# A change to a kernel

A Trainium2 kernel in raw Bass. Each change is traced through the code before it is run; then its result is given, and at the end why.

## The inputs

From the reference program:

~~~python
D_MODEL = 1024
BATCH = 1
SEQ = 256
DEPTH = 1
CTX_LEN = 256
GRID_W = 64
EPS = 1e-6
N_MOD = 9
D_FF = 2816
M_HEADS = 4
M_HD = 128
M_W = M_HEADS * M_HD
CONV_W = 3
CHUNK = 128
POOL_WINDOWS = (2, 4, 8, 16)
POOL_GROUPS = len(POOL_WINDOWS)
POOL_W = 512
POOL_GW = POOL_W // POOL_GROUPS
MIX_W = M_W + POOL_W
M_COLS = 3 * M_W + 4 * M_HEADS
IN_COLS = M_COLS + POOL_W
DEPTH_2 = 2
CHUNK_2 = 64
Q_BLOCK = 128
N_BRANCHES = 3
BRANCH_WIDTH = 512
SB_HEADS = 8
SB_HEAD_DIM = BRANCH_WIDTH // SB_HEADS
CONV_CHANNELS = BRANCH_WIDTH
CONV_WIDTH = 31
GLA_HEADS = 4
GLA_KEY_DIM = BRANCH_WIDTH // 2
GLA_VALUE_DIM = BRANCH_WIDTH
GLA_HEAD_K = GLA_KEY_DIM // GLA_HEADS
GLA_HEAD_V = GLA_VALUE_DIM // GLA_HEADS
GLA_GATE_RANK = 16
GLA_GATE_TAU = 16.0
NORM_EPS = 1e-6
IN_WIDTHS = (
    BRANCH_WIDTH, BRANCH_WIDTH, BRANCH_WIDTH,
    2 * CONV_CHANNELS,
    GLA_KEY_DIM, GLA_KEY_DIM, GLA_VALUE_DIM,
    GLA_VALUE_DIM,
    GLA_GATE_RANK,
    N_BRANCHES * D_MODEL,
)
def setup_inputs(seed=0):
    out = dict(first_inputs(seed))
    for name, value in second_inputs(seed + 1).items():
        if name != "x":
            out[name + "_2"] = value
    return out
def setup_inputs(seed=0):
    import zlib
    import numpy as np
    out = dict(_drawn_inputs(seed))
    spreads = {}
    factors = {'conv_b': 3.141,
     'i_bias': 6.059,
     'head_norm': 2.898,
     'conv_ln_b_2': 5.466,
     'gla_b_alpha_2': 8.0}
    for name, (base, spread) in spreads.items():
        noise = np.random.default_rng([zlib.crc32(name.encode()), seed]).standard_normal(out[name].shape)
        drawn = base * np.exp(spread * noise) if base else spread * noise
        out[name] = __import__('jax').numpy.asarray(drawn.astype(out[name].dtype))
    for name, factor in factors.items():
        out[name] = (out[name] * factor).astype(out[name].dtype)
    return out
~~~

## The kernel

This version passes the check below. Parts that the changes do not touch are left out, as marked.

~~~python
from contextlib import ExitStack
import numpy as np
import concourse.bass as bass
from concourse import mybir
F32 = mybir.dt.float32
F32R = mybir.dt.float32r
ALU = mybir.AluOpType
ACT = mybir.ActivationFunctionType
AX = mybir.AxisListType.X
D, T, FF = 1024, 256, 2816
EPS = 1e-6
NEG = -1e30
NRAW, NSPL = 4, 23
TAIL, LEAD = 7, 7
HALF_H = 22528
OPENED = (0, 1, 2, 3, 5, 4)
CV = {}
# ... lines 18 to 20 left out
    CV[_name] = _at
# ... lines 22 to 25 left out
def constants():
# ... lines 27 to 47 left out
    pm = np.zeros((4, 256, 256))
    for g, win in enumerate((2, 4, 8, 16)):
        lo, hi = win // 2, win - 1 - win // 2
        def mean(size):
# ... lines 52 to 54 left out
        pm[g] = (np.kron(mean(4), mean(64)) - np.eye(256)).T
# ... lines 56 to 61 left out
NG = 11
MODS = (0, 2, 1, 3, 4, 5, 6, 7, 8, 9, 12, 13, 10, 11, 14, 15, 16, 17)
EARLY, MIDDLE, LATE = 10, 14, (3, 5)
# ... lines 65 to 69 left out
class Tables:
    def __init__(self, I):
        self.I = I
        self.units, self.subs, self.spent = [], [], []
        self.bank, self.uses, self.turn = {}, [0] * 8, 0
        self.first, self.inner, self.open, self.hidden = {}, 0, None, 2 * NG
        self.raw_value, self.raw_total, self.subs_through = [], [0] * NRAW, []
        self.mod_units, self.mod_read = {}, {}
        self.slot, self.due, self.before, self.holder = [], [], [], [None] * NSPL
        self.ring, self.guard, self.once = range(4), {}, set()
        self.walk()
    def place(self):
# ... lines 82 to 84 left out
        if s in self.guard:
            kind, key, due, _ = self.guard.pop(s)
# ... lines 87 to 99 left out
    def widen(self, slots, kind, key, at=None, once=False):
        at = len(self.subs) if at is None else at
        for s in slots:
            if kind == "bank":
                b, n = self.bank[key]
                self.guard[s] = (b, n + 1, at, at - 0.5)
            else:
                self.guard[s] = (kind, key, key + 2 if kind == "spent" else at, key + 0.5 if kind == "spent" else at - 0.5)
            if once:
                self.once.add(s)
        self.ring = [*self.ring, *slots]
    def take(self, *key, bank=None):
        b = self.turn % 8 if bank is None else bank
        self.bank[key] = (b, self.uses[b])
        self.uses[b] += 1
        if bank is None:
            self.turn += 1
# ... lines 117 to 125 left out
    def product(self, key, banks, loads):
        for i in range(banks):
            self.take(*key, i)
        self.first[key] = q0 = len(self.subs)
        loads()
        for q in range(q0, len(self.subs) - 1):
            self.inner += 1
            self.spent.append((None, self.inner))
        b, n = self.bank[(*key, banks - 1)]
        self.spent.append((b, n + 1))
# ... lines 136 to 138 left out
    def cols(self, w, c, width):
# ... lines 140 to 144 left out
    def mod(self, nb):
        self.take("mod", nb)
        self.mod_units[nb] = len(self.units)
        for kh in range(2):
            self.mod_read[len(self.units)] = (nb, kh, len(self.mod_units))
            self.unit([(slice(0, 2048), 4, self.I["w_mod"][kh * 512:kh * 512 + 512, nb * 512:nb * 512 + 512].rearrange("(k p) n -> p k n", p=128))], 0, 0)
        self.settle()
        self.open = nb
    def settle(self):
        if self.open is not None:
            for s in range(mod_banks(self.open)):
                self.take("mod2", self.open, s)
            self.open = None
    def shape(self, *key):
        for half in range(2):
            self.take(*key, half)
# ... lines 161 to 178 left out
    def ffn(self, f, wg, wu, wd, ahead):
        late = [MODS[n] for n in (16, 17)]
# ... lines 181 to 203 left out
    def walk(self):
        I = self.I
# ... lines 206 to 227 left out
        self.widen((9,), "hidden", 2 * NG)
# ... lines 229 to 238 stand in the diff
            self.ffn(2 + 2 * l, I["ffn1_w_gate_2"][l], I["ffn1_w_up_2"][l], I["ffn1_w_down_2"][l], ("shm", l, 0))
            self.mixer(l)
            self.ffn(3 + 2 * l, I["ffn2_w_gate_2"][l], I["ffn2_w_up_2"][l], I["ffn2_w_down_2"][l], ("sh", 4, 0) if l == 0 else None)
    def out_product(self):
        q0 = self.first["wo1", 0] = len(self.subs)
# ... lines 244 to 249 stand in the diff
        for n in range(8):
            if n in (5, 7):
                b, v = self.bank["wo1", n // 6, 1]
# ... lines 253 to 257 left out
        for at in range(0, 22, 4):
# ... lines 259 to 284 left out
    def latent(self):
# ... lines 286 to 295 left out
        self.mod(MODS[MIDDLE])
        for h in range(4):
            self.take("qk", h)
# ... lines 299 to 324 stand in the diff
        gate = lambda c: put(f"gate{c}", 2, 4112 + 512 * c, 512)
        n = 0
        def steps(count):
# ... lines 328 to 379 left out
class Memory:
    def __init__(self, nc, stack, I, out):
        self.nc, self.I, self.out = nc, I, out
# ... lines 383 to 386 left out
        self.full = [sem(f"bank_full{i}") for i in range(8)]
        self.free = [sem(f"bank_free{i}") for i in range(8)]
# ... lines 389 to 392 left out
        self.ld_cols, self.ld_ident, self.ld_x, self.ld_ctx, self.ld_sel = (sem(f"ld_{n}") for n in ("cols", "ident", "x", "ctx", "sel"))
        self.ld_gp, self.ld_gate, self.ld_ml, self.ld_mlm, self.ld_pm, self.ld_post, self.ld_mix = (
            sem(f"ld_{n}") for n in ("gp", "gate", "ml", "mlm", "pm", "post", "mix"))
        self.ld_bmod = [sem(f"ld_bmod{i}") for i in range(2)]
        self.c_silu, self.mod_half = sem("c_silu_done"), sem("mod_half_read")
        self.hid_done, self.lf_log, self.st_end, self.st_exp, self.po_dve, self.po_act, self.to_done = (
            sem(n) for n in ("hidden_done", "lf_log_done", "state_end_done", "state_exp_done", "po_dve_done", "po_act_done", "to_done"))
        self.conv1, self.u_done, self.qt_done, self.kv_done, self.e_done, self.qs_done = (
            sem(n) for n in ("conv1_done", "u_done", "qt_done", "kv_done", "e_exp_done", "qs_done"))
# ... lines 402 to 414 left out
    def at(self, off, name, shape, dt=F32):
        size = (4 * int(np.prod(shape[1:])) + 31) // 32 * 32
        assert off + size <= self.high, (name, off, size, self.high)
        return self.nc.alloc_sbuf_tensor_at(name, shape, dt, offset=off), off + size
    def place(self):
# ... lines 420 to 430 left out
        self.cols, o = self.at(o, "cols", [128, NCOL])
        self.stats, o = self.at(o, "stats", [128, 24, 8])
        self.fullb, xt = self.at(o, "full", [128, 2, 512])
        self.xTh, o = self.at(xt, "xTh", [128, 8, 256], F32R)
        self.xTl, mid = self.at(o, "xTl", [128, 8, 256], F32R)
# ... lines 436 to 454 left out
        gate = xt + 45056
        self.split_slot(7, gate + 4096)
        self.split_slot(8, gate + 12288)
        self.gate, rest = self.at(gate, "gate", [128, 6, 2, 512])
# ... lines 459 to 507 left out
        self.Rx, o = self.at(o, "Rx", [64, 7, 256])
        self.pm, o = self.at(self.h, "pm", [128, 4, 2, 256])
        self.uPx, o = self.at(o, "uPx", [128, 4, 258])
        self.vax, o = self.at(o, "vax", [128, 2, 4, 129])
        self.og, o = self.at(o, "og", [128, 2, 512])
# ... lines 513 to 517 left out
        self.yT, o = self.at(o, "yT", [128, 2, 512])
# ... lines 519 to 522 left out
        self.pu, o = self.at(o, "pu", [128, 2, 512])
        self.qT1, o = self.at(o, "qT1", [128, 4, 256])
        assert o <= self.top
        self.Mh = self.at(self.h + 8192, "Mh", [128, 2, 512])[0]
# ... lines 527 to 535 left out
        self.wp, o = self.at(o, "wp", [128, 4, 128])
        self.hn, o = self.at(o, "hn", [128, 512])
        self.hst, o = self.at(o, "hst1", [128, 4, 8])
# ... lines 539 to 543 left out
        self.dT = self.at(xt + 12288, "dT", [128, 4, 256])[0]
# ... lines 545 to 576 left out
class Sync:
    def __init__(self, m, e):
        for u, sources in enumerate(m.t.units):
            if u - NRAW in m.t.mod_read:
                nb, half, count = m.t.mod_read[u - NRAW]
# ... lines 582 to 584 left out
                else:
                    e.wait_ge(m.mod_half, count)
# ... lines 587 to 600 left out
class Pool:
    def __init__(self, m, e):
        I, t = m.I, m.t
# ... lines 604 to 607 left out
        for k in range(2, 18):
# ... lines 609 to 617 left out
            if k == 14:
                b, n = t.bank["st", 1, 1, 1]
                e.wait_ge(m.full[b], n + 1)
                e.dma_start(m.wq[:, :, :], I["w_q"].rearrange("h d e -> d h e")).then_inc(m.ld_ml, 16)
                e.dma_start(m.wp[:, :, :], I["pool_w"].rearrange("g c d -> c g d")).then_inc(m.ld_ml, 16)
                e.dma_start(m.selj[:, :, :].rearrange("p j n -> p (j n)"), I["selj"]).then_inc(m.ld_ml, 16)
                e.dma_start(m.hn[:, :], I["head_norm"].partition_broadcast(128)).then_inc(m.ld_ml, 16)
            b, n = t.bank["mod", MODS[k - 2]]
            e.wait_ge(m.free[b], n + 1)
            e.dma_start(m.brow[0:2, k % 2, :], bias(k)).then_inc(m.ld_bmod[k % 2], 16)
            if k == 15:
                e.wait_ge(m.x_new, 8)
                e.dma_start(m.mlm[:, :, :].rearrange("p j n -> p (j n)"), I["mlm"]).then_inc(m.ld_mlm, 16)
                e.dma_start(m.gp[:, 0, :], I["norm_post"][2:3, :].partition_broadcast(128)).then_inc(m.ld_gp, 16)
        e.wait_ge(m.conv1, 8)
        e.wait_ge(m.to_done, 2)
        e.dma_start(m.pm[:, :, :, :].rearrange("p a b c -> p (a b c)"), I["pool"]).then_inc(m.ld_pm, 16)
        new = 2 * (4 + 2 + 2)
        for l in range(2):
            for j in range(3):
                e.wait_ge(m.x_new, new)
# ... lines 639 to 648 left out
class Tensor:
# ... lines 650 to 661 left out
    def bank(self, *key):
        b, n = self.t.bank[key]
        if n:
            self.e.wait_ge(self.m.free[b], n)
        return self.m.psum[b], self.m.full[b]
    def evacuated(self, *key):
        b, n = self.t.bank[key]
        self.e.wait_ge(self.m.free[b], n + 1)
    def mm(self, o, lhsT, rhs, start, stop):
        return self.e.matmul(o, lhsT, rhs, start=start, stop=stop, skip_group_check=True)
# ... lines 672 to 675 left out
    def product(self, keys, xT, n, nsub, kk, width, need, lead=0, tail=0, hooks={}, between={}, each=None, order=None):
# ... lines 677 to 714 left out
    def product_w(self, key, xT, ntok, nsub, kk, width, each=None, between={}, need={}):
        m, e = self.m, self.e
        hi, lo = xT
        q0 = self.t.first[key]
# ... lines 719 to 743 left out
        bank, full = self.bank(*key, half)
# ... lines 745 to 748 left out
    def shape_z(self, key, i):
        m = self.m
        for half in range(2):
            self.nn += 1
            self.e.wait_ge(m.normed, self.nn)
            self.turned(key, half, m.z[:, i % 2, :])
        self.nx += 2
        self.ready[i] = self.nx
# ... lines 757 to 770 left out
    def mod(self):
        m, e = self.m, self.e
        n, nb = self.nmod, MODS[self.nmod]
        u0 = self.t.mod_units[nb]
        if n == 0:
            e.wait_ge(m.c_silu, 1)
        bank, full = self.bank("mod", nb)
        for kh in range(2):
            e.wait_ge(m.raw_in[(u0 + kh) % NRAW], self.t.raw_value[u0 + kh])
            for k in range(4):
                ins = self.mm(bank[32 * k:32 * k + 32, :], m.sct[:, 4 * kh + k, :], m.raw[:, (u0 + kh) % NRAW, k * 512:k * 512 + 512],
                              kh == 0, kh == 1)
            ins.then_inc(full if kh else m.mod_half, 1)
        self.settle()
        self.nmod += 1
    def settle(self):
        if self.nopen == self.nmod:
            return
        m, e = self.m, self.e
        n, nb = self.nopen, MODS[self.nopen]
        self.nopen += 1
        row = m.modr[:, n % 2, :]
        if n == 0:
            e.wait_ge(m.ld_sel, 16)
        self.evacuated("mod", nb)
        if nb // 2 % 3 < 2:
            bank, full = self.bank("mod2", nb, 0)
            for q in range(4):
                ins = self.mm(bank[:, 2 * q:2 * q + 2], row[:, q * 128:q * 128 + 128], m.selm[:, 0:2], q == 0, q == 3)
            ins.then_inc(full, 1)
        else:
            for s in range(mod_banks(nb)):
                bank, full = self.bank("mod2", nb, s)
                self.mm(bank[:, :], m.selm[:, 2 + 128 * s:130 + 128 * s], row, True, True).then_inc(full, 1)
# ... lines 805 to 807 left out
        bank, full = self.bank("turn", f, g, 0)
# ... lines 809 to 815 left out
        bank, full = self.bank("rows", f)
# ... lines 817 to 819 left out
    def ffn(self, f, xT, shape, ahead, lead, tail, spots):
# ... lines 821 to 841 left out
        self.product([("dn", f, 0, 0), ("dn", f, 0, 1)], (hTh, hTl), 2, NG, 2, 512, need, tail=tail,
                     hooks={(1, 2 * NG - tail + spots[1]): ahead} if ahead else {})
    def idle(self, s, i):
        pass
    def hidden(self, f, xT, beside=None, tail=0, hooks={}, between={}):
# ... lines 847 to 859 left out
    def first_block(self):
        m, e = self.m, self.e
        cT, xT = (m.cTh, m.cTl), (m.xTh, m.xTl)
# ... lines 863 to 876 left out
        self.hidden("x", xT, self.beside, 6, {(1, 2 * NG - 6 + 5): lambda: self.shape_z(("sh1", 0), 0)})
# ... lines 878 to 891 stand in the diff
        for n, name in enumerate(("gi", "gf")):
            bank, full = self.bank(name, part)
            self.mm(bank[0:64, 0:256], m.selg[:, n * 64:n * 64 + 64], g16[:, :], True, True).then_inc(full, 1)
    def keys(self, i, u, tile):
        m = self.m
        bank, full = self.bank("kt", i)
# ... lines 898 to 909 left out
    def beside(self, g):
# ... lines 911 to 924 left out
        if g == 6:
            e.wait_ge(m.to_done, 1)
# ... lines 927 to 938 left out
    def latent(self):
        m, e = self.m, self.e
        xT = (m.xTh, m.xTl)
# ... lines 942 to 946 left out
        e.wait_ge(m.ld_ml, 64)
        for h in range(4):
            bank, full = self.bank("qk", h)
            e.wait_ge(m.u_done, 4 + h + 1)
            self.mm(bank[:, 0:256], m.wq[:, h, :], m.u[:, h, :], True, False)
            self.mm(bank[:, 256:512], m.wk[:, h, :], m.u[:, h, :], False, True).then_inc(full, 1)
# ... lines 953 to 960 stand in the diff
                self.evacuated("qk", h)
# ... lines 962 to 966 left out
        e.wait_ge(m.to_done, 2)
        bank, full = self.bank("TO", "x")
# ... lines 969 to 974 stand in the diff
            ins = self.mm(bank[:, 4 * j:4 * j + 3], m.selj[:, j, :], m.mst[:, 9:12], j == 0, j == 7)
        ins.then_inc(full, 1)
# ... lines 977 to 982 stand in the diff
                d, h = k // 4, k % 4
                bank, full = self.bank("E", k)
                self.mm(bank[:, :], m.selj[:, k, :], m.TO[:, 0:2, :].rearrange("p a n -> p (a n)"), True, False)
                for i in range(2):
                    ins = self.mm(bank[:, i * 128:i * 128 + 128], m.ident[:, :], m.mlm[:, d, :], False, i == 1)
# ... lines 988 to 1008 stand in the diff
        bank, full = self.bank("AV", k)
# ... lines 1010 to 1017 left out
    def heads(self, l, M, count):
        m, e = self.m, self.e
        e.wait_ge(m.hm_done, count)
        for h in range(2):
            bank, full = self.bank("ho", l, h)
            for c in range(2):
                for i in range(2):
                    ins = e.transpose(bank[:, c * 256 + i * 128:c * 256 + i * 128 + 128],
                                      M[:, i, (2 * h + c) * 128:(2 * h + c + 1) * 128], m.ident[:, :])
            ins.then_inc(full, 1)
    def mixer(self, l):
        m, e = self.m, self.e
        xT = (m.xTh, m.xTl)
        self.product([("gate0", l), ("gate5", l)], xT, 2, 4, 2, 512, self.own, lead=8,
                     hooks={(0, 7): lambda: self.shape_z(("shm", l, 1), 1)})
# ... lines 1033 to 1043 left out
        bank, full = self.bank("la", l)
# ... lines 1045 to 1048 left out
        step = [0]
# ... lines 1050 to 1062 left out
        def sticks(h):
# ... lines 1064 to 1069 left out
            self.mm(bank[:, 256:384], NL, m.spl[:, r, 256:384], False, True).then_inc(m.stick_mm, 1)
# ... lines 1071 to 1089 left out
        def decays():
# ... lines 1091 to 1137 left out
        bank, full = self.bank("mu", l)
# ... lines 1139 to 1144 left out
        bank, full = self.bank("var", l)
# ... lines 1146 to 1177 left out
        self.product([("wo2", l, 0), ("wo2", l, 1)], xT, 2, 4, 2, 512, merged, tail=TAIL,
                     hooks={(1, 8 - TAIL + 4): lambda: self.shape_x(("sh", 3 + 2 * l, 0), 0)})
class Halves:
    def __init__(self):
        self.half = self.pair = self.stat = self.sumsq = self.rstd = self.new = self.sil = 0
# ... lines 1183 to 1188 stand in the diff
        e.dma_start(m.selm[:, :], m.I["selm"]).then_inc(m.ld_sel, 16)
# ... lines 1190 to 1199 left out
    def fill(self):
# ... lines 1201 to 1213 left out
        e.activation(m.wh[t.slot[q]][:, 0:width], m.raw[:, u % NRAW, j * width:(j + 1) * width], ACT.Copy).then_inc(m.whi_done, 1)
        self.hq += 1
    def force(self, n):
        while self.hq < n:
# ... lines 1218 to 1224 stand in the diff
            ahead = self.used + self.pending
            self.force(ahead + min(lead, spot + 2))
            before()
            self.force(ahead + lead)
            if then:
                then()
            for _ in range(self.pending + lead):
                self.use()
            self.pending = 0
        for u in range(lead, nsub):
            self.force(self.used + 1)
            self.use()
            if u in between:
                between[u]()
            if each:
                each()
    def filled(self, *key):
        b, n = self.t.bank[key]
        self.e.wait_ge(self.m.full[b], n + 1)
        return self.m.psum[b], self.m.free[b]
    def evacuated(self, *key):
        b, n = self.t.bank[key]
        self.e.wait_ge(self.m.free[b], n + 1)
# ... lines 1248 to 1250 left out
    def hi(self, dst, src):
        self.n.pair += 1
        self.e.activation(dst, src, ACT.Copy).then_inc(self.m.pair_hi, 1)
    def square(self, ss, src):
# ... lines 1255 to 1257 left out
        self.e.activation(self.m.junk[:, 0:src.shape[-1]], src, ACT.Square, accum_out=ss).then_inc(self.m.sumsq, 1)
    def shift(self, key, half, j, s, xTh, i):
        m, e = self.m, self.e
        sc, sh, k = m.gcol[:, j, s, :], m.modc[:, j, 0, s, :], 4 * half
        bank, free = self.filled(*key, half)
        full = m.fullb[:, self.n.half % 2, :].rearrange("p (c n) -> p c n", c=4)
# ... lines 1264 to 1272 left out
    def shape(self, key, j, s, xTh):
        for half in range(2):
            self.shift(key, half, j, s, xTh, key[-1] % 2)
# ... lines 1276 to 1288 left out
        st = self.stat()
# ... lines 1290 to 1301 left out
        bank, _ = self.filled("turn", f, g, 0)
        self.hi(hTh[:, 2 * g:2 * g + 2, :].rearrange("p c n -> p (c n)"), bank[:, :])
    def gate(self, f, g, sil, rs=None):
# ... lines 1305 to 1308 left out
    def ffn(self, f, scaled, renorm, ahead, lead, tail, spots, pre=5, more=5, rest=7):
# ... lines 1310 to 1325 left out
        self.stream(8, lead=lead, spot=spots[0], before=before, then=scales if scaled else None)
# ... lines 1327 to 1353 left out
    def last(self, nsub, keys, renorm, ahead, tail, pre, more, rest, late=False):
        m, e = self.m, self.e
        st = [self.stat() for _ in range(2)]
# ... lines 1357 to 1387 left out
        bank, free = self.filled("up", f, g, 0)
# ... lines 1389 to 1397 left out
    def first_block(self):
# ... lines 1399 to 1401 left out
        e.activation(m.sct[:, :, 0:2], m.cols[:, CV["c"]:CV["c"] + 16].rearrange("p (k s) -> p k s", s=2), ACT.Silu).then_inc(m.c_silu, 1)
# ... lines 1403 to 1416 left out
        st = [self.stat() for _ in range(2)]
# ... lines 1418 to 1439 left out
        self.last(NG, [[("dn", "x", 0, half, i) for i in range(2)] for half in range(2)], True,
# ... lines 1441 to 1447 stand in the diff
        f, t1 = R[:, 0, :], R[:, 1, :]
        e.preload_act_table_set("natural_log_exp_and_others")
        self.evacuated("gf", part)
        e.activation(t1, f, ACT.Abs).then_inc(m.act, 1)
        self.own()
        e.activation(t1, t1, ACT.Exp, scale=-1.0).then_inc(m.act, 1)
        self.own()
        e.activation(t1, t1, ACT.Ln, bias=1.0).then_inc(m.lf_log, 1)
# ... lines 1456 to 1462 left out
    def context_conv(self):
        m, e = self.m, self.e
        for h in range(4):
            e.wait_ge(m.conv1, h + 1)
            e.activation(m.uc[:, h, :], m.uc[:, h, :], ACT.Silu).then_inc(m.u_done, 1)
    def keys(self, tiles, kt):
        for n, i in enumerate(tiles):
            bank, free = self.filled("kt", i)
            self.e.activation(kt[:, n, :], bank[:, :], ACT.Copy, scale=float(128) ** -0.5).then_inc(free, 1)
    def columns(self, name, uP):
        for half in range(2):
            bank, free = self.filled("u", name, half)
            self.e.activation(uP[:, 2 * half:2 * half + 2, 1:257], bank[:, :].rearrange("p (c n) -> p c n", c=2), ACT.Copy).then_inc(free, 1)
# ... lines 1476 to 1486 left out
    def latent(self):
        m, e = self.m, self.e
        self.stream(8, lead=6, spot=5, before=lambda: self.shape(("sh1", 1), 1, 0, m.xTh))
        for i in range(2):
# ... lines 1491 to 1510 stand in the diff
            bank, _ = self.filled("E", k)
            if k >= 4:
                self.filled("AV", k - 4)
            for i in range(2):
# ... lines 1515 to 1527 stand in the diff
    def decays(self):
        m, e = self.m, self.e
        w, cm = m.Rx[:, 5, :], m.Rx[:, 6, :]
# ... lines 1531 to 1539 left out
    def latent_conv(self):
        m, e = self.m, self.e
        for h in range(4):
            e.wait_ge(m.conv1, 4 + h + 1)
            e.activation(m.u[:, h, :], m.u[:, h, :], ACT.Silu).then_inc(m.u_done, 1)
    def mixer(self, l):
# ... lines 1546 to 1548 left out
        def evac(o, func, *key, scale=1.0, cols=slice(0, 512)):
            bank, free = self.filled(*key)
            e.activation(o, bank[:, cols], func, scale=scale).then_inc(free, 1)
        self.stream(8, lead=8, spot=7, before=before)
# ... lines 1553 to 1579 left out
        bank, _ = self.filled("la", l)
# ... lines 1581 to 1585 left out
        step = [0]
# ... lines 1587 to 1616 left out
        self.stream(4, each=each)
        for i in range(2):
            bank, _ = self.filled("gk", l, i)
            e.activation(m.gk[:, i, :], bank[:, 0:256], ACT.Copy).then_inc(m.gk_done, 1)
        bank, free = self.filled("ch", l)
# ... lines 1622 to 1624 left out
        self.stream(4, each=each)
        for i in range(2):
            evac(m.gate[:, 1, i, :], ACT.Copy, "gate1", l, i)
        H, M = (m.z[:, i, :].rearrange("p (t n) -> p t n", t=2) for i in range(2))
        def reads():
            for i in range(2):
                for x in range(2):
                    bank, free = self.filled("go", l, i, x)
                    o = H[:, i, :].rearrange("p (a b n) -> p a b n", a=2, b=2)[:, :, x, :]
                    e.activation(o, bank[:, 0:256].rearrange("p (a n) -> p a n", a=2), ACT.Copy).then_inc(free, 1)
            self.evacuated("go", l, 1, 1)
            e.activation(M, H, ACT.Square).then_inc(m.hsq_done, 1)
        self.stream(4, between={2: reads}, each=each)
# ... lines 1638 to 1648 left out
        def opened(c):
            if c in (3, 4):
                self.evacuated(f"gate{c}", l, 1)
            for i in range(2):
                e.activation(m.gate[:, c, i, :], m.gate[:, c, i, :], ACT.Sigmoid).then_inc(m.open_done, 1)
        self.stream(4, between={n: lambda n=n: opened(OPENED[n]) for n in range(4)})
# ... lines 1655 to 1658 left out
        for c in range(4):
# ... lines 1660 to 1662 left out
            e.activation(y[:, c, :], y[:, c, :], ACT.Silu, scale=m.cols[:, a:a + 1], bias=m.cols[:, b:b + 1]).then_inc(m.act, 1)
# ... lines 1664 to 1668 left out
        for half in range(2):
            for i in range(2):
                bank, _ = self.filled("mg", l, i, half)
                self.hi(m.xTh[:, 4 * half:4 * half + 4, i * 128:i * 128 + 128], bank[:, :].rearrange("p (c n) -> p c n", c=4))
        self.last(4, [[("wo2", l, half, i) for i in range(2)] for half in range(2)], False, lambda: self.shape_x(("sh", 3 + 2 * l, 0)), TAIL, 7, 7, 7, late=True)
# ... lines 1674 to 1679 stand in the diff
            np2 = CV["np2"] + 24 * l
            gain = [m.cols[:, np2 + 8 * j:np2 + 8 * j + 8] for j in range(3)]
# ... lines 1682 to 1688 left out
    def step(self):
        self.nv += 1
        return self.nv
    def own(self):
        self.e.wait_ge(self.m.dve, self.step())
# ... lines 1694 to 1701 left out
    def force(self, n):
        while self.lq < n:
# ... lines 1704 to 1710 stand in the diff
            ahead = self.used + self.pending
            self.force(ahead + min(lead, spot + 2))
            before()
            self.force(ahead + lead)
            if then:
                then()
            for _ in range(self.pending + lead):
                self.use()
            self.pending = 0
        for u in range(lead, nsub):
            self.force(self.used + 1)
            self.use()
            if u in between:
                between[u]()
            if each:
                each()
    def filled(self, *key):
        b, n = self.t.bank[key]
        self.e.wait_ge(self.m.full[b], n + 1)
        return self.m.psum[b], self.m.free[b]
    def evacuated(self, *key):
        b, n = self.t.bank[key]
        self.e.wait_ge(self.m.free[b], n + 1)
# ... lines 1734 to 1767 left out
        st = self.stat()
# ... lines 1769 to 1777 left out
    def shifted(self, xTl, xTh, i, halves=(0, 1)):
        m = self.m
        for half in halves:
            full = m.fullb[:, self.n.half % 2, :].rearrange("p (c n) -> p c n", c=4)
            d = slice(4 * half, 4 * half + 4), slice(i * 128, i * 128 + 128)
            self.lo(xTl[:, d[0], d[1]], full, xTh[:, d[0], d[1]]).then_inc(m.xt_done, 1)
            self.n.half += 1
# ... lines 1785 to 1796 left out
    def mod(self):
        m, e = self.m, self.e
        n, nb = self.nmod, MODS[self.nmod]
        if n >= 2:
            self.filled("mod2", MODS[n - 2], mod_banks(MODS[n - 2]) - 1)
        e.wait_ge(m.ld_bmod[n % 2], 16 * (n // 2 + 1))
        bank, free = self.filled("mod", nb)
        e.tensor_tensor(m.modr[:, n % 2, :], bank[:, :], m.brow[:, n % 2, :], ALU.add).then_inc(free, 1)
        self.settle()
        self.nmod += 1
    def settle(self):
        if self.nopen == self.nmod:
            return
        m, e = self.m, self.e
        nb = MODS[self.nopen]
        self.nopen += 1
        j, kind, half = nb // 6, nb // 2 % 3, nb % 2
        if kind < 2:
            bank, free = self.filled("mod2", nb, 0)
            cs = slice(half * 4, half * 4 + 4)
            for s in range(2):
                src = bank[:, s:8:2]
                if kind == 0:
                    ins = e.tensor_copy(m.modc[:, j, 0, s, cs], src)
                else:
                    a = CV["np1"] + 8 * j + half * 4
                    ins = e.scalar_tensor_tensor(out=m.gcol[:, j, s, cs], in0=src, scalar=1.0, in1=m.cols[:, a:a + 4], op0=ALU.add, op1=ALU.mult)
            ins.then_inc(free, 1)
        else:
            if half == 0:
                e.wait_ge(m.ld_gp, (32, 48, 64)[j])
            for s in range(mod_banks(nb)):
                bank, free = self.filled("mod2", nb, s)
                o = m.gp[:, s if j == 0 else j % 2, half * 512:half * 512 + 512]
                e.tensor_tensor(o, o, bank[:, :], ALU.mult).then_inc(free, 1)
    def turn(self, f, g, hTh, hTl):
        bank, free = self.held("turn", f, g, 0)
        o = [h[:, 2 * g:2 * g + 2, :].rearrange("p c n -> p (c n)") for h in (hTh, hTl)]
        self.lo(o[1], bank[:, :], o[0]).then_inc(free, 1)
    def gate(self, f, g, sil, htok):
# ... lines 1837 to 1842 left out
    def ffn(self, f, gain, gp, renorm, ahead, lead, tail, spots, pre=5, more=5, rest=7, loaded=None):
# ... lines 1844 to 1854 left out
        self.stream(8, lead=lead, spot=spots[0], before=before, then=scales if gain is not None else None)
# ... lines 1856 to 1892 left out
        st, fl = self.stat(), self.stat()
# ... lines 1894 to 1915 left out
    def last(self, nsub, keys, gp, res, renorm, ahead, tail, pre, more, rest, late=False, loaded=None, floor=None):
        m, e = self.m, self.e
        st = [self.stat() for _ in range(2)]
# ... lines 1919 to 1964 left out
        bank, free = self.filled("up", f, g, 1)
# ... lines 1966 to 1972 left out
    def first_block(self):
# ... lines 1974 to 1999 left out
        st, floor = [self.stat() for _ in range(2)], [0, 0]
# ... lines 2001 to 2034 left out
        self.last(NG, [[("dn", "x", 0, half, i) for i in range(2)] for half in range(2)], gp[0], 0.5, True,
# ... lines 2036 to 2042 stand in the diff
        fw, bw = slice(0, 32), slice(32, 64)
        if part == "c":
# ... lines 2045 to 2049 left out
    def logged(self, part, R, count):
        m, e = self.m, self.e
        e.wait_ge(m.lf_log, count)
# ... lines 2053 to 2075 left out
    def conv1(self, uP, u):
# ... lines 2077 to 2079 left out
        for h in range(4):
# ... lines 2081 to 2087 left out
            e.scalar_tensor_tensor(out=uh, in0=uP[:, h, 2:258], scalar=c2, in1=uh, op0=ALU.mult, op1=ALU.add).then_inc(m.conv1, 1)
# ... lines 2089 to 2096 left out
        bank, free = self.filled("gin", name, 0)
# ... lines 2098 to 2117 left out
    def context_out(self):
# ... lines 2119 to 2122 left out
        e.tensor_copy(m.Rc[bw, 2, :], m.Rc[bw, 1, :][:, ::-1]).then_inc(m.to_done, 1)
# ... lines 2124 to 2143 left out
    def latent(self):
        m, e = self.m, self.e
        self.stream(8, lead=6, spot=5, before=lambda: self.shifted(m.xTl, m.xTh, 1))
        self.values("x", m.vax)
        e.memset(m.uPx[:, :, 0:258:257], 0.0).then_inc(m.dve, 1)
# ... lines 2149 to 2164 stand in the diff
        bank, free = self.filled("AO")
        e.tensor_copy(m.AO[:, :, 0:3], bank[:, 0:32].rearrange("p (j c) -> p j c", c=4)[:, :, 0:3]).then_inc(free, 1)
# ... lines 2167 to 2172 left out
        self.evacuated("AO")
        for j in range(8):
# ... lines 2175 to 2186 stand in the diff
                if k < 4:
                    bank, free = self.filled("st", k // 2, 2, k % 2)
                    for p in range(2):
                        j = 2 * k + p
                        e.wait_ge(m.dve, first[j])
# ... lines 2192 to 2198 left out
                bank, free = self.held("E", k)
                e.tensor_tensor(m.qs[:, k % 4, :], m.qT1[:, h, :], bank[:, 256:512], ALU.mult).then_inc(free, 1)
# ... lines 2201 to 2215 stand in the diff
        self.run("x", m.Rx, 2)
# ... lines 2217 to 2221 left out
    def latent_out(self):
# ... lines 2223 to 2228 left out
        ins.then_inc(m.to_done, 1)
    def attended(self, k):
        m, e = self.m, self.e
        d, h, dn = k // 4, k % 4, m.den[:, k, :]
        bank, free = self.filled("AV", k)
# ... lines 2234 to 2242 left out
        for i in range(2):
            hh, src = m.fullb[:, i, h * 128:h * 128 + 128], bank[:, i * 256:i * 256 + 128]
            if d == 0:
                ins = e.tensor_scalar(hh, src, dn[:, 2 + i:3 + i], None, ALU.mult)
# ... lines 2247 to 2256 stand in the diff
        e.tensor_reduce(st[:, 0, :].rearrange("p (t h) -> p t h", h=4), M.rearrange("p t (h n) -> p t h n", h=4), AX, ALU.add).then_inc(m.dve, 1)
        self.own()
        e.tensor_scalar(st[:, 1, :], st[:, 0, :], 0.5 / 128, 0.5 * EPS, ALU.mult, ALU.add).then_inc(m.dve, 1)
        self.own()
        self.rsqrt(st[:, 2, :], st[:, 1, :], st[:, 3, :], None)
    def head_gate(self, M, H, gate, st):
        for i in range(2):
            for h in range(4):
                c = slice(h * 128, h * 128 + 128)
                ins = self.e.scalar_tensor_tensor(out=M[:, i, c], in0=H[:, i, c], scalar=st[:, 2, 4 * i + h:4 * i + h + 1], in1=gate[:, i, c],
                                                  op0=ALU.mult, op1=ALU.mult)
        ins.then_inc(self.m.hm_done, 1)
    def head_split(self, l, xT):
        for h in range(2):
            bank, free = self.held("ho", l, h)
            o = [t[:, 2 * h:2 * h + 2, :].rearrange("p c n -> p (c n)") for t in xT]
            self.lo(o[1], bank[:, :], o[0]).then_inc(free, 1)
    def mixer(self, l, gain, gp):
# ... lines 2275 to 2278 left out
        def tap():
# ... lines 2280 to 2282 left out
            for c in range(4):
# ... lines 2284 to 2286 left out
                if j == 0:
                    e.tensor_scalar(y[:, c, :], m.uC[:, c, 0:256], w_, m.cols[:, b:b + 1], ALU.mult, ALU.add).then_inc(m.dve, 1)
# ... lines 2289 to 2297 left out
        self.stream(8, lead=8, spot=7, before=lambda: self.gained(("shm", l, 1), 1, gain[1]))
# ... lines 2299 to 2310 left out
        self.stream(1, each=tap)
        bank, free = self.filled("lr", l, 0)
        e.tensor_copy(m.lr[0:16, :], bank[0:16, 0:256]).then_inc(free, 1)
        self.stream(2, each=tap)
        self.stream(4, each=tap)
# ... lines 2316 to 2318 left out
        self.stream(2, each=tap)
        step = [0]
# ... lines 2321 to 2341 left out
        bank, free = self.held("la", l)
# ... lines 2343 to 2348 left out
        self.stream(4, each=each)
# ... lines 2350 to 2359 left out
        self.stream(4, each=each)
# ... lines 2361 to 2381 left out
        self.stream(4, between={0: lambda: chunks(0, 1), 1: lambda: chunks(2, 3)}, each=each)
# ... lines 2383 to 2385 left out
        bank, free = self.filled("mu", l)
# ... lines 2387 to 2389 left out
        H, M = (m.z[:, i, :].rearrange("p (t n) -> p t n", t=2) for i in range(2))
        self.stream(4, between={0: lambda: self.head_rms(M, m.hst2, 2 + l), 1: lambda: self.head_gate(M, H, m.gr, m.hst2)})
# ... lines 2392 to 2476 left out
~~~

## The check

Each version is built for the chip and then run in the instruction-level simulator with its race detector on. The run must end, and the outputs must be finite and agree with the reference within bounds. A version can fail by a data race, a semaphore race, a deadlock, NaN or inf, wrong values, a read of memory that it has not written, or a refusal by the build. The simulator fills memory that was never written with NaN and refuses most reads of bytes that still belong to an earlier tile.

## Change 1, to the kernel above

~~~diff
--- before.py
+++ after.py
@@ -229,10 +229,7 @@
         self.product(("dn", "x", 0, 1), 2, lambda: self.second_half(wd))
         self.shape("sh1", 0)
         self.latent()
-        self.widen((4, 5, 6), "bank", ("ho", "ml", 1))
-        at = len(self.subs)
         self.out_product()
-        self.widen((12, 13, 14), "bank", ("ho", "ml", 1), at, True)
         self.shape("sh", 1, 0)
         self.ffn(1, w[1, :, 0:FF], w[1, :, FF:2 * FF], I["ffn_w_out"][1], ("sh", 2, 0))
         for l in range(2):
@@ -244,6 +241,11 @@
         for half in range(2):
             for i in range(2):
                 self.take("wo1", half, i)
+        for h in range(2):
+            self.take("ho", "ml", h)
+        self.settle()
+        self.widen((4, 5, 6), "bank", ("ho", "ml", 1), q0 + 2)
+        self.widen((12, 13, 14), "bank", ("ho", "ml", 1), q0 + 2, True)
         for kh in (1, 0):
             for half in range(2):
                 self.rows(self.I["w_out"][kh * 512:kh * 512 + 512, half * 512:half * 512 + 512], 4)
@@ -299,26 +301,23 @@
         self.settle()
         for i in range(2):
             self.take("kt", i)
-        self.mod(MODS[MIDDLE + 1])
-        self.settle()
         for p in range(2):
             self.take("KQ", p)
         self.take("TO", "x")
+        for n in range(2):
+            self.take("mean", n)
         self.take("AO")
         for d in DIRECTIONS:
             for p in range(2):
                 self.take("st", d, 2, p)
+        for n in range(2):
+            self.take("pool", n)
         for k in range(10):
             if k < 8:
                 self.take("E", k)
             if k >= 2:
                 self.take("AV", k - 2)
-        for n in range(2):
-            self.take("mean", n)
-        for n in range(2):
-            self.take("pool", n)
-        for h in range(2):
-            self.take("ho", "ml", h)
+        self.mod(MODS[MIDDLE + 1])
     def mixer(self, l):
         w = self.I["w_in_2"][l]
         put = lambda name, banks, c, width: self.product((name, l), banks, lambda: self.cols(w, c, width))
@@ -878,14 +877,14 @@
         self.latent()
         self.renewed(2)
         order = [(("wo1", half), 2 * kh + v, 2 * (1 - kh) + v) for kh in (1, 0) for half in range(2) for v in range(2)]
-        self.product([("wo1", 0), ("wo1", 1)], xT, 2, 4, 2, 512, self.mixed, tail=4, hooks={(1, 7): lambda: self.shape_z(("sh", 1, 0), 0)}, order=order)
+        self.product([("wo1", 0), ("wo1", 1)], xT, 2, 4, 2, 512, self.mixed, tail=6, order=order, hooks={
+            (0, 3): lambda: self.heads("ml", m.Mh, 1), (1, 2): self.settle, (1, 7): lambda: self.shape_z(("sh", 1, 0), 0)})
         self.ffn(1, xT, lambda i: self.shape_z(("sh", 1, i), i), lambda: self.shape_x(("sh", 2, 0), 0), 6, 6, (5, 4))
     def mixed(self, s, i):
         if s == 0 and i == 0:
             self.e.wait_ge(self.m.mt_done, 2)
-        if s == 4 and i == 0:
-            self.evacuated("ho", "ml", 0)
-            self.evacuated("ho", "ml", 1)
+        if s in (4, 5) and i == 0:
+            self.evacuated("ho", "ml", s - 4)
     def gates(self, part, g16):
         m = self.m
         self.evacuated("gin", part, 0)
@@ -953,8 +952,6 @@
         self.settle()
         for i in range(2):
             self.keys(i, m.u, i)
-        self.mod()
-        self.settle()
         for p in range(2):
             bank, full = self.bank("KQ", p)
             for h in (2 * p, 2 * p + 1):
@@ -969,6 +966,14 @@
         for n, (kind, tl) in enumerate(((2, 0), (2, 1), (3, 0), (3, 1), (5, 0), (5, 1))):
             ins = e.transpose(bank[:, n * 64:n * 64 + 64], m.TO[:, kind, tl * 128:tl * 128 + 128], m.ident[0:64, 0:64])
         ins.then_inc(full, 1)
+        e.wait_ge(m.ld_pm, 16)
+        for n in range(2):
+            bank, full = self.bank("mean", n)
+            for g in (2 * n, 2 * n + 1):
+                for i in range(2):
+                    ins = self.mm(bank[:, g % 2 * 256:g % 2 * 256 + 256], m.pu[:, i, g * 128:g * 128 + 128], m.pm[:, g, i, :],
+                                  g % 2 == 0 and i == 0, g % 2 == 1 and i == 1)
+            ins.then_inc(full, 1)
         bank, full = self.bank("AO")
         e.wait_ge(m.st_exp, 1)
         for j in range(8):
@@ -977,6 +982,12 @@
         for d in DIRECTIONS:
             self.evacuated("kt", d)
             self.states(d, 2, m.kt[:, d, :], m.kv, 16 + 4 * d)
+        for n in range(2):
+            self.evacuated("mean", n)
+            bank, full = self.bank("pool", n)
+            for g in (2 * n, 2 * n + 1):
+                ins = self.mm(bank[:, g % 2 * 256:g % 2 * 256 + 256], m.wp[:, g, :], m.dT[:, g, :], g % 2 == 0, g % 2 == 1)
+            ins.then_inc(full, 1)
         e.wait_ge(m.ld_mlm, 16)
         for k in range(10):
             if k < 8:
@@ -988,21 +999,7 @@
                 ins.then_inc(full, 1)
             if k >= 2:
                 self.values(k - 2)
-        e.wait_ge(m.ld_pm, 16)
-        for n in range(2):
-            bank, full = self.bank("mean", n)
-            for g in (2 * n, 2 * n + 1):
-                for i in range(2):
-                    ins = self.mm(bank[:, g % 2 * 256:g % 2 * 256 + 256], m.pu[:, i, g * 128:g * 128 + 128], m.pm[:, g, i, :],
-                                  g % 2 == 0 and i == 0, g % 2 == 1 and i == 1)
-            ins.then_inc(full, 1)
-        for n in range(2):
-            self.evacuated("mean", n)
-            bank, full = self.bank("pool", n)
-            for g in (2 * n, 2 * n + 1):
-                ins = self.mm(bank[:, g % 2 * 256:g % 2 * 256 + 256], m.wp[:, g, :], m.dT[:, g, :], g % 2 == 0, g % 2 == 1)
-            ins.then_inc(full, 1)
-        self.heads("ml", m.Mh, 1)
+        self.mod()
     def values(self, k):
         m = self.m
         d, h = k // 4, k % 4
@@ -1183,6 +1180,7 @@
 class Scalar:
     def __init__(self, m, e):
         self.m, self.e, self.t, self.n = m, e, m.t, Halves()
+        self.limit = len(m.t.subs)
         self.hq = self.used = self.na = self.pending = 0
         self.new, self.st = [0] * 4, [None] * 4
         e.dma_start(m.cols[:, :], m.I["cols"]).then_inc(m.ld_cols, 16)
@@ -1218,7 +1216,7 @@
             self.fill()
     def use(self):
         self.used += 1
-        while self.hq < len(self.t.subs) and self.t.due[self.hq] <= self.used:
+        while self.hq < self.limit and self.t.due[self.hq] <= self.used:
             self.fill()
     def stream(self, nsub, lead=0, spot=1, before=None, then=None, between={}, each=None):
         if lead:
@@ -1441,7 +1439,7 @@
                   lambda: self.shape(("sh1", 0), 1, 0, m.xTh), 6, 1, 5, 5)
         self.latent()
         self.last(4, [[("wo1", half, i) for i in range(2)] for half in range(2)], True,
-                  lambda: self.shape(("sh", 1, 0), 2, 0, m.xTh), 4, 6, 6, 6, late=True)
+                  lambda: self.shape(("sh", 1, 0), 2, 0, m.xTh), 6, 4, 4, 6, late=True)
         self.ffn(1, False, False, lambda: self.shape_x(("sh", 2, 0)), 6, 6, (5, 4), 4, 6, 6)
     def log_gates(self, part, R):
         m, e = self.m, self.e
@@ -1491,20 +1489,25 @@
             bank, free = self.filled("og", i)
             e.activation(m.og[:, i, :], bank[:, :], ACT.Sigmoid).then_inc(free, 1)
         self.stream(1)
-        self.stream(4, between={3: lambda: self.log_gates("x", m.Rx)})
+        self.limit = self.t.first["wo1", 0]
+        self.stream(4)
         self.columns("x", m.uPx)
-        self.stream(4, between={1: self.latent_conv, 3: self.decays})
+        self.stream(4, between={0: lambda: self.log_gates("x", m.Rx), 1: self.latent_conv, 3: self.decays})
+        self.limit = len(self.t.subs)
         for i in range(2):
             bank, free = self.filled("pu", i)
             e.activation(m.pu[:, i, :], bank[:, :], ACT.Copy).then_inc(free, 1)
         for h in range(4):
             bank, _ = self.filled("qk", h)
             e.activation(m.qT1[:, h, :], bank[:, 0:256], ACT.Copy).then_inc(m.qt_done, 1)
+        self.force(self.used + 4)
         self.keys((0, 1), m.kt)
         for p in range(2):
             bank, free = self.filled("KQ", p)
             e.activation(m.KQ[:, 2 * p:2 * p + 2, :].rearrange("p c n -> p (c n)"), bank[:, :], ACT.Copy).then_inc(free, 1)
-        self.force(self.used + 4)
+        for n in range(2):
+            bank, free = self.filled("mean", n)
+            e.activation(m.dT[:, 2 * n:2 * n + 2, :].rearrange("p c n -> p (c n)"), bank[:, :], ACT.Copy).then_inc(free, 1)
         e.preload_act_table_set("natural_log_exp_and_others")
         for k in range(8):
             row = k // 4 * 32 + k % 4
@@ -1515,13 +1518,11 @@
                 ins = e.activation(m.E[:, k % 4, i * 128:i * 128 + 128], bank[:, i * 128:i * 128 + 128], ACT.Exp, bias=m.Cx[:, i, row:row + 1])
             ins.then_inc(m.e_done, 1)
         for n in range(2):
-            bank, free = self.filled("mean", n)
-            e.activation(m.dT[:, 2 * n:2 * n + 2, :].rearrange("p c n -> p (c n)"), bank[:, :], ACT.Copy).then_inc(free, 1)
-        for n in range(2):
             self.evacuated("pool", n)
             self.hi(m.xTh[:, 4 + 2 * n:6 + 2 * n, :].rearrange("p c n -> p (c n)"), m.yT[:, n, :])
         self.evacuated("AV", 7)
         e.activation(m.Mh[:, :, :], m.fullb[:, :, :], ACT.Square).then_inc(m.hsq_done, 1)
+        self.force(self.used + 6)
         for h in range(2):
             bank, _ = self.filled("ho", "ml", h)
             self.hi(m.xTh[:, 2 * h:2 * h + 2, :].rearrange("p c n -> p (c n)"), bank[:, :])
@@ -1674,6 +1675,7 @@
 class Vector:
     def __init__(self, m, e):
         self.m, self.e, self.t, self.n = m, e, m.t, Halves()
+        self.limit = len(m.t.subs)
         self.lq = self.used = self.nv = self.nmod = self.nopen = self.pending = 0
         self.first_block()
         for l in range(2):
@@ -1704,7 +1706,7 @@
             self.fill()
     def use(self):
         self.used += 1
-        while self.lq < len(self.t.subs) and self.t.due[self.lq] <= self.used:
+        while self.lq < self.limit and self.t.due[self.lq] <= self.used:
             self.fill()
     def stream(self, nsub, lead=0, spot=1, before=None, then=None, between={}, each=None):
         if lead:
@@ -2036,7 +2038,7 @@
                   lambda: self.shifted(m.xTl, m.xTh, 0), 6, 1, 5, 5)
         self.latent()
         self.last(4, [[("wo1", half, i) for i in range(2)] for half in range(2)], gp[1], 1.0, True,
-                  lambda: self.shifted(m.xTl, m.xTh, 0), 4, 6, 6, 6, late=True)
+                  lambda: self.shifted(m.xTl, m.xTh, 0), 6, 4, 4, 6, late=True)
         self.ffn(1, None, gp[0], False, lambda: self.gained(("sh", 2, 0), 0, m.cols[:, CV["np2"]:CV["np2"] + 8]), 6, 6, (5, 4), 4, 6, 6)
     def biased(self, part, R):
         m, e = self.m, self.e
@@ -2149,16 +2151,23 @@
         self.step()
         self.stream(1)
         self.gate_columns("x", m.g16)
+        self.limit = self.t.first["wo1", 0]
         self.stream(4, between={2: lambda: self.biased("x", m.Rx)})
         self.stream(4, between={0: lambda: self.conv1(m.uPx, m.u), 1: self.latent_gates, 3: self.latent_out})
+        self.limit = len(self.t.subs)
         self.mod()
         KS = float(128) ** -0.5
         for h in range(4):
             bank, free = self.held("qk", h)
             e.wait_ge(m.qt_done, h + 1)
             e.tensor_scalar(m.kT1[:, h, :], bank[:, 256:512], KS, None, ALU.mult).then_inc(free, 1)
-        self.mod()
         self.settle()
+        e.wait_ge(m.ld_ml, 64)
+        for i in range(2):
+            self.evacuated("og", i)
+            e.tensor_tensor(m.og[:, i, :], m.og[:, i, :], m.hn[:, :], ALU.mult).then_inc(m.dve, 1)
+            self.step()
+        self.force(self.used + 4)
         bank, free = self.filled("TO", "x")
         e.tensor_copy(m.Cx[:, :, :], bank[:, 0:384].rearrange("p (n j) -> p n j", j=64)).then_inc(free, 1)
         self.evacuated("TO", "x")
@@ -2175,12 +2184,12 @@
             e.scalar_tensor_tensor(out=m.S[:, j, j // 4, :], in0=m.S0[:, j, :], scalar=m.AO[:, j, 1:2], in1=m.S1[:, j, :],
                                    op0=ALU.mult, op1=ALU.add).then_inc(m.dve, 1)
         first = [self.step() for _ in range(8)]
-        e.wait_ge(m.ld_ml, 64)
-        for i in range(2):
-            self.evacuated("og", i)
-            e.tensor_tensor(m.og[:, i, :], m.og[:, i, :], m.hn[:, :], ALU.mult).then_inc(m.dve, 1)
-            self.step()
-        self.force(self.used + 4)
+        for n in range(2):
+            bank, free = self.filled("pool", n)
+            for g in range(2):
+                s = CV["ps"] + 2 * n + g
+                ins = e.tensor_scalar(m.yT[:, n, g * 256:g * 256 + 256], bank[:, g * 256:g * 256 + 256], m.cols[:, s:s + 1], None, ALU.mult)
+            ins.then_inc(free, 1)
         for k in range(10):
             if k < 8:
                 d, h = k // 4, k % 4
@@ -2201,15 +2210,14 @@
             if k >= 2:
                 self.attended(k - 2)
         for n in range(2):
-            bank, free = self.filled("pool", n)
-            for g in range(2):
-                s = CV["ps"] + 2 * n + g
-                ins = e.tensor_scalar(m.yT[:, n, g * 256:g * 256 + 256], bank[:, g * 256:g * 256 + 256], m.cols[:, s:s + 1], None, ALU.mult)
-            ins.then_inc(free, 1)
-        for n in range(2):
             o = [t[:, 4 + 2 * n:6 + 2 * n, :].rearrange("p c n -> p (c n)") for t in (m.xTl, m.xTh)]
             self.lo(o[0], m.yT[:, n, :], o[1]).then_inc(m.mt_done, 1)
-        self.heads("ml", m.Mh, m.fullb, m.og, m.hst, (m.xTh, m.xTl), 1)
+        self.head_rms(m.Mh, m.hst, 1)
+        self.head_gate(m.Mh, m.fullb, m.og, m.hst)
+        self.force(self.used + 6)
+        self.mod()
+        self.head_split("ml", (m.xTh, m.xTl))
+        self.settle()
     def latent_gates(self):
         m, e = self.m, self.e
         self.logged("x", m.Rx, 2)
@@ -2247,10 +2255,6 @@
             else:
                 ins = e.scalar_tensor_tensor(out=hh, in0=src, scalar=dn[:, 2 + i:3 + i], in1=hh, op0=ALU.mult, op1=ALU.add)
         ins.then_inc(free, 1)
-    def heads(self, l, M, H, gate, st, xT, count):
-        self.head_rms(M, st, count)
-        self.head_gate(M, H, gate, st)
-        self.head_split(l, xT)
     def head_rms(self, M, st, count):
         m, e = self.m, self.e
         e.wait_ge(m.hsq_done, count)
~~~

### Trace

1. Hunks in order.
 - `walk`: the two `widen` calls leave `walk` and move into `out_product`. They still cover split slots 4,5,6 and 12,13,14, guarded by bank key `("ho","ml",1)`, and `at` is now `q0 + 2`.
 - `out_product`: takes `("ho","ml",h)` after the four `wo1` takes, then calls `settle()`, then the widens.
 - `Tables.latent`: "mean" moves to after "TO", "pool" to after "st", and `mod(MODS[MIDDLE + 1])` goes to the end with no settle. The "ho" takes leave.
 - Tensor `first_block`/`mixed`: tail 4 becomes 6; hooks (0,3) heads and (1,2) settle are added; the waits split over s = 4 and 5.
 - Tensor `latent`: mod+settle removed, mean and pool matmuls moved early, `heads` removed, `self.mod()` at the end.
 - Scalar: `limit`, `use`, tail arguments, `log_gates` moved, `force(self.used + 4)` moved and `force(self.used + 6)` added, mean copy moved.
 - Vector: `limit`, `use`, tail arguments, second `mod` moved, og multiply moved earlier, pool read moved, `heads` inlined with mod and settle inside.

2. Bank order: does each engine agree with the table? A bank is fixed by the order of `take` calls.
 - Table tail: kt0, kt1, KQ0, KQ1, TO, mean0, mean1, AO, st (2 directions by 2), pool0, pool1, E/AV, mod, then `wo1` (0,0),(0,1),(1,0),(1,1), ho0, ho1, then mod2 by `settle()`.
 - Tensor order: kt, KQ, TO, mean, AO, states, pool, E/AV, mod, then wo1 with hook heads and hook settle inside it. Within each bank this matches the table.

3. Bank collisions by turn count from kt0 = b:
 - kt0 b, kt1 b+1, KQ0 b+2, KQ1 b+3, TO b+4, mean0 b+5, mean1 b+6, AO b+7.
 - st(0,0) b, st(0,1) b+1, st(1,0) b+2, st(1,1) b+3, pool0 b+4, pool1 b+5.
 - E0 b+6, E1 b+7, E2 b, AV0 b+1, E3 b+2, AV1 b+3, E4 b+4, AV2 b+5, E5 b+6, AV3 b+7, E6 b, AV4 b+1, E7 b+2, AV5 b+3, AV6 b+4, AV7 b+5.
 - mod b+6, wo1 at b+7, b, b+1, b+2, ho at b+3 and b+4, mod2 from b+5.
 - The `DIRECTIONS` length is not printed; two is taken from `16 + 4 * d` and `k // 2` for k < 4.

4. Does any reuse wait for a reader that comes later on its own engine?
 - st(0,0) needs kt0 free: Scalar `keys`, early. st(1,0) needs KQ0 free: Scalar evacuates KQ before mean.
 - pool0 needs TO free: Vector copies TO before AO. pool1 needs mean0 free, which `evacuated("mean", 0)` asks for anyway.
 - E0 needs mean1 free (Scalar, before E). E1 needs AO free (Vector).
 - E2 needs st(0,0) free, read by Vector at k = 0; AV0 needs st(0,1), read at k = 1.
 - Tensor at k = 2 issues E2 and then values(0) into b+1. Vector at k = 1 reads st (key (0,2,1)) and E1; neither needs AV0.
 - E3 at Tensor k = 3 needs st(1,0), which Vector reads at its k = 2. Vector k = 2 then holds E2 (issued) and runs `attended(0)`, needing AV0 (issued at Tensor k = 2).
 - AV1 needs st(1,1), read at Vector k = 3 before it holds E3, which was issued just before AV1. So no cycle.
 - E4 needs pool0 free and AV2 needs pool1 free. Vector now reads both before its k loop, so they are free.

5. Does Vector's pool read before the loop depend on something later? It waits on `full` of pool n; the Tensor pool needs mean evacuated by Scalar, and `states`.
 - Scalar's mean copy follows qk, `force(self.used + 4)`, keys and KQ. Tensor's mean needs `ld_pm` >= 16.
 - Pool engine (DMA): `ld_pm` is issued after the mod loop, k = 2..17, then conv1 >= 8 and to_done >= 2. That loop waits, at k, on `e.wait_ge(m.free[b], n + 1)` for `MODS[k - 2]`, so for k = 17 it waits for MODS[15] to be freed.
 - Mod numbering: MIDDLE = 14, so `MODS[MIDDLE]` is index 14 and the moved one is index 15. MODS[14] = 14 and MODS[15] = 15.
 - So `ld_pm` is issued only after Vector frees mod bank of index 15, which Vector does in its second `self.mod()`.

6. Where does that second mod now stand? Is it index 15?
 - Table: `self.mod(MODS[MIDDLE])` early in `latent`, and `self.mod(MODS[MIDDLE + 1])` now last. `take("mod", nb)` with nb = MODS[15] = 15.
 - `ffn` holds `late = [MODS[n] for n in (16, 17)]`, which confirms that indices 16 and 17 come after.
 - Pool loop `range(2, 18)`: the lines `b, n = t.bank["mod", MODS[k - 2]]` and `e.wait_ge(m.free[b], n + 1)` run for every k, 17 included, unless a left-out line (609 to 617) skips. Those lines sit before `if k == 14`; a `continue` for 17 would leave brow for mod 17 unloaded, while Vector needs `ld_bmod[17 % 2]` at 16 * (17 // 2 + 1) = 144, that is nine loads on that parity.
 - k = 17 therefore waits for free of bank["mod", 15] to reach its use number.

7. Who frees it? Vector `mod` with n = 15: `e.tensor_tensor(m.modr..., bank...).then_inc(free, 1)`. Its place in Vector after the change is after `self.head_gate(...)` and `self.force(self.used + 6)`.
 - Before that Vector must pass `self.filled("pool", n)`, which stands before its k loop.
 - Tensor issues pool only after mean, and mean only after `e.wait_ge(m.ld_pm, 16)`.
 - Tensor's own `self.mod()` for index 15 stands after the E/AV loop, after that same wait.

8. Could the free count on that bank be met by other users? The wait is for n + 1, with n earlier uses of the bank; bank b+6's uses before mod 15 are mean1, E5 and so on. Each use frees once, so n + 1 needs mod 15's own free (mod's take comes last in `latent`). The tally of n cannot be reached early, since E0 and E5 in b+6 are themselves issued after mean.

9. Is the order in the Pool engine really serial? `e.dma_start(m.pm...)` is in Pool's stream after the loop; its engine waits run in program order, and `wait_ge` at k = 17 blocks all that follows. No printed line issues `ld_pm` elsewhere; the part after line 639 comes later still.
 - In the version before, mod 15 was run by Tensor right after `keys` and by Vector after qk, both ahead of `ld_pm`, so the loop finished. The move removed that.

10. The cycle: Tensor waits `ld_pm` >= 16 → Pool waits free of mod 15 → Vector's second mod waits for Tensor's mod 15 (and Vector itself stops at pool/AO) → Tensor is still at `ld_pm`. The k = 15 step, which waits for free of MODS[13] and x_new 8, and k = 16, for MODS[14], can pass; k = 17 cannot.

11. Other places, briefly.
 - Memory for early `pm`: `pm` is placed at `self.h`, and `Mh` at `self.h + 8192` overlaps `pm`, which is [128,4,2,256] F32, 8192 bytes per partition; so `Mh` starts exactly past it.
 - `dT` at xt + 12288 lies in xTl (xTh takes 8192 bytes from xt, xTl the next 8192). Scalar writes it after mean; the projections that read xTl precede mean on Tensor, and mean's `full` increment completes after them.
 - Vector's og multiply now waits `ld_ml` 64 earlier; those DMAs are issued at k = 14, on a wait for the context "st" bank, so nothing circular there.
 - The left-out lines of the `fill` bodies are not decided here.

12. Weighing. The cycle of step 10 rests on printed waits and holds on every schedule, since no increment can replace mod 15's free. It is met before any possible effect of the widened slots. One reservation: lines 609 to 617 are unseen, but the nine-load count in step 6 speaks against a skip. The forecast is that the run stalls with Tensor at `ld_pm`.

Verdict before the run: it deadlocks (chance of passing: 4 in 100).

### Result

The version deadlocked.

~~~text
DeadlockException: Deadlock detected!
simulate(): machine quiescent with 28 timeline(s) still parked — deadlock:
  core 0 I-1155: parked on SemWait { wait: SyncWait { sync_type: semaphore, id: 118, ant_name: Some("bank_free3"), wait_mode: sem_ge_imm, wait_value: Some(21), wait_reg: None }, receive_overhead_ns: 8 }
  core 0 I-12346: parked on SemWait { wait: SyncWait { sync_type: semaphore, id: 142, ant_name: Some("ld_pm"), wait_mode: sem_ge_imm, wait_value: Some(16), wait_reg: None }, receive_overhead_ns: 12 }
  core 0 I-2002: parked on SemWait { wait: SyncWait { sync_type: semaphore, id: 109, ant_name: Some("bank_full2"), wait_mode: sem_ge_imm, wait_value: Some(18), wait_reg: None }, receive_overhead_ns: 8 }
  core 0 I-482: parked on SemWait { wait: SyncWait { sync_type: semaphore, id: 148, ant_name: Some("mod_half_read"), wait_mode: sem_ge_imm, wait_value: Some(16), wait_reg: None }, receive_overhead_ns: 0 }
[cut]
~~~

## Trying a fix

Step 10 found this cycle. `bank_free3` at 21 is Pool's `k = 17` wait for mod 15, `ld_pm` at 16 is Tensor before "mean", `bank_full2` at 18 fits Scalar's wait for mean0, and `mod_half_read` at 16 is Sync's for mod 15. The `pm` load must precede Pool's `k = 17` wait.

~~~diff
--- before.py
+++ after.py
@@ -629,7 +629,10 @@
                 e.dma_start(m.mlm[:, :, :].rearrange("p j n -> p (j n)"), I["mlm"]).then_inc(m.ld_mlm, 16)
                 e.dma_start(m.gp[:, 0, :], I["norm_post"][2:3, :].partition_broadcast(128)).then_inc(m.ld_gp, 16)
-        e.wait_ge(m.conv1, 8)
-        e.wait_ge(m.to_done, 2)
-        e.dma_start(m.pm[:, :, :, :].rearrange("p a b c -> p (a b c)"), I["pool"]).then_inc(m.ld_pm, 16)
+            if k == 16:
+                b, n = t.bank["kt", 1]
+                e.wait_ge(m.full[b], n + 1)
+                e.wait_ge(m.conv1, 8)
+                e.wait_ge(m.to_done, 2)
+                e.dma_start(m.pm[:, :, :, :].rearrange("p a b c -> p (a b c)"), I["pool"]).then_inc(m.ld_pm, 16)
         new = 2 * (4 + 2 + 2)
         for l in range(2):
~~~

At `k = 16` Pool waits only for mod 14 and for work that Tensor and Vector finish before "mean", so `ld_pm` rises and mod 15 can follow. The wait for `("kt", 1)` keeps the order behind Tensor's keys that mod 15's free used to give the space of `pm`. The main risk is a second fault that the stall hid: the widened slots with `force(self.used + 6)`, or the early `dT` and `yT` writes over unseen neighbours. Chance of passing: 72 in 100.

The patched version deadlocked.

~~~text
DeadlockException: Deadlock detected!
simulate(): machine quiescent with 40 timeline(s) still parked — deadlock:
  core 0 I-1161: parked on SemWait { wait: SyncWait { sync_type: semaphore, id: 132, ant_name: Some("x_half_new"), wait_mode: sem_ge_imm, wait_value: Some(16), wait_reg: None }, receive_overhead_ns: 8 }
  core 0 I-12569: parked on DeviceAcquire { device: Engine { engine: PE, component: WAIT_STAGE }, role: OTHER, parts: DeviceParts { mask: 65535, mode: 0 } }
  core 0 I-12569: parked on SemWait { wait: SyncWait { sync_type: semaphore, id: 105, ant_name: Some("wlo_done"), wait_mode: sem_ge_imm, wait_value: Some(165), wait_reg: None }, receive_overhead_ns: 29 }
  core 0 I-12570: parked on DeviceAcquire { device: Engine { engine: PE, component: WAIT_STAGE }, role: OTHER, parts: DeviceParts { mask: 65535, mode: 0 } }
[cut]
~~~

### A second try, on top of the first

The first fault is gone: Pool has passed its mod loop and waits for `x_half_new` at 16, which the block after "wo1" has to raise. A second one now shows. Tensor waits for `wlo_done` at 165. That is likely sub 6 of the eight "wo1" subs, the left-out widths giving a `q0` of 158. Vector has forced six of them with `force(self.used + 6)`, then runs `mod()`, `head_split` and `settle()`. Its `settle` waits for the bank "mod2" of mod 15, and only the new hook `(1, 2): self.settle` fills that. With `tail=6`, Tensor runs subs 2 to 7 of `i = 0` before it reaches `(1, 2)`, so it needs subs 6 and 7, which Vector splits only in `last`. Tensor has to settle before sub 6. At `(0, 5)` it comes after `heads` at `(0, 3)`, as the bank table has it.

~~~diff
--- before.py
+++ after.py
@@ -882,5 +882,5 @@
         order = [(("wo1", half), 2 * kh + v, 2 * (1 - kh) + v) for kh in (1, 0) for half in range(2) for v in range(2)]
         self.product([("wo1", 0), ("wo1", 1)], xT, 2, 4, 2, 512, self.mixed, tail=6, order=order, hooks={
-            (0, 3): lambda: self.heads("ml", m.Mh, 1), (1, 2): self.settle, (1, 7): lambda: self.shape_z(("sh", 1, 0), 0)})
+            (0, 3): lambda: self.heads("ml", m.Mh, 1), (0, 5): self.settle, (1, 7): lambda: self.shape_z(("sh", 1, 0), 0)})
         self.ffn(1, xT, lambda i: self.shape_z(("sh", 1, i), i), lambda: self.shape_x(("sh", 2, 0), 0), 6, 6, (5, 4))
     def mixed(self, s, i):
~~~

Six split subs carry Tensor to `(0, 5)` whether the hook runs before or after its sub. Its settle needs mod 15 evacuated, which Vector does before `head_split`, and a bank that AV7 freed, so Vector passes `settle` and splits subs 6 and 7. The order within each bank stays that of the table. What remains is a later fault in the unseen parts of `last` or `fill` with the widened slots, or a race over `dT`, `yT` or `pm`. Chance of passing: 72 in 100.

The patched version passed the check.

The last run confirms both repairs together. The first was also run alone and ended in the second deadlock; the second was not run alone, and the patched version was not run on a chip. The load before Pool's `k = 17` wait and the hook at `(0, 5)` cure the two deadlocks. The added wait for `("kt", 1)` plays no part in curing the deadlock; it keeps an order that the version before had, and no printed line shows whether the space of `pm` needs it. The `q0` of 158, and which subs precede `(1, 2)`, were guesses at the left-out `product` lines and widths. The printed part of the second message shows Tensor's wait for `wlo_done` but not Vector's wait in `settle`, which was inferred from the code; that moving this one hook ended the stall bears it out.

## Why change 1 failed

A queue that waits in program order raises a semaphore only after every wait ahead of the DMA that carries it. Before the change, Tensor ran mod 15 right after `keys`, ahead of its wait for `ld_pm`, so Pool's loop could end.

The second fault has the same form. Vector may wait for a product in `settle` only if Tensor can issue that product with the splits Vector has made so far. Before the change, Tensor and Vector both settled mod 15 in `latent`, ahead of the "wo1" product, so that product's splits played no part.

A chip would hang too: both cycles lie in the program's own semaphore waits.

The trace in hindsight. The forecast was right, by the real cause. Steps 5 to 10 decided it, step 10 closing the cycle. One claim is false but decides nothing: step 11 says `Mh` overlaps `pm`, though by its own count `pm` takes 8192 bytes and `Mh`, at `self.h + 8192`, starts just past it. The result settles the doubt of step 6 about the left-out lines: Pool does wait on mod 15. Step 2 compared bank order but did not ask whether hook (1, 2) lets Vector pass its settle with six splits made. That second deadlock was missed; the run of the first try showed it, and the patched version moves the hook.

To carry over. When a wait on a DMA's semaphore moves earlier, or a product moves later, follow the issuing queue in program order and check that no wait ahead of that DMA needs a product that now stands behind the wait on its semaphore. Do the same for each hook: count what the waiting engine has supplied by then.
